# Low halves of the output-projection weights formed by a negated ScalarE copy and an accumulating GpSimd DMA

A Trainium2 kernel in raw Bass, reviewed for correctness before it was run.

## The reference

~~~python
import math
import jax, jax.numpy as jnp
from jax import lax
import numpy as np
D_MODEL = 2048
BATCH = 1
SEQ = 256
DEPTH = 1
HEAD_DIM = 128
N_HEAD_SLOTS = 8
DILATED_GROUPS = ((128, 1), (512, 4), (2048, 16))
N_GROUPS = len(DILATED_GROUPS)
ATTN_WIDTH = N_HEAD_SLOTS * HEAD_DIM
POOL_WINDOWS = (2, 4, 8, 16)
N_POOL_GROUPS = len(POOL_WINDOWS)
POOL_WIDTH = D_MODEL // 2
POOL_GROUP = POOL_WIDTH // N_POOL_GROUPS
N_BRANCHES = 2
SPLIT_SIZES = (N_GROUPS * ATTN_WIDTH,
               N_GROUPS * ATTN_WIDTH,
               N_GROUPS * ATTN_WIDTH,
               ATTN_WIDTH,
               POOL_WIDTH,
               POOL_WIDTH,
               N_BRANCHES * D_MODEL)
IN_WIDTH = sum(SPLIT_SIZES)
DEEPNORM_ALPHA = (2.0 * DEPTH) ** 0.25
DEEPNORM_BETA = (8.0 * DEPTH) ** -0.25
LN_EPS = 1e-5
NEG_INF = -1e30
kernel_name = "hybrid_dilated_attn_pool_gated_deepnorm"
def layer_norm(x, gamma, beta):
    xf = x.astype(jnp.float32)
    mu = jnp.mean(xf, axis=-1, keepdims=True)
    var = jnp.mean(jnp.square(xf - mu), axis=-1, keepdims=True)
    y = (xf - mu) * lax.rsqrt(var + LN_EPS) * gamma.astype(jnp.float32) + beta.astype(jnp.float32)
    return y.astype(x.dtype)
def dilated_window_attention(q, k, v, window, dilation):
    B, S, H, hd = q.shape
    steps = window // dilation
    span = steps * dilation
    Sp = -(-S // span) * span
    L = Sp // dilation
    nb = L // steps
    def to_blocks(t):
        t = jnp.pad(t, ((0, 0), (0, Sp - S), (0, 0), (0, 0)))
        t = t.reshape(B, L, dilation, H, hd).transpose(0, 2, 1, 3, 4)
        return t.reshape(B, dilation, nb, steps, H, hd)
    def with_prev(t):
        prev = jnp.pad(t[:, :, :-1], ((0, 0), (0, 0), (1, 0), (0, 0), (0, 0), (0, 0)))
        return jnp.concatenate([prev, t], axis=3)
    qb = to_blocks(q)
    kb = with_prev(to_blocks(k))
    vb = with_prev(to_blocks(v))
    scores = jnp.einsum('brnqhd,brnkhd->brnhqk', qb, kb,
                        preferred_element_type=jnp.float32) * (hd ** -0.5)
    qi = np.arange(steps)[:, None]
    kj = np.arange(2 * steps)[None, :]
    dist = steps + qi - kj
    blk = np.arange(nb)[:, None, None]
    mask = (dist >= 0) & (dist <= steps) & ((blk > 0) | (kj >= steps))[...]
    scores = jnp.where(jnp.asarray(mask)[None, None, :, None], scores, NEG_INF)
    m = jnp.max(scores, axis=-1, keepdims=True)
    e = jnp.exp(scores - m)
    den = jnp.sum(e, axis=-1)
    o = jnp.einsum('brnhqk,brnkhd->brnqhd', e.astype(v.dtype), vb,
                   preferred_element_type=jnp.float32)
    o = o / jnp.transpose(den, (0, 1, 2, 4, 3))[..., None]
    lse = m[..., 0] + jnp.log(den)
    o = o.reshape(B, dilation, L, H, hd).transpose(0, 2, 1, 3, 4).reshape(B, Sp, H, hd)[:, :S]
    lse = jnp.transpose(lse, (0, 1, 2, 4, 3)).reshape(B, dilation, L, H)
    lse = lse.transpose(0, 2, 1, 3).reshape(B, Sp, H)[:, :S]
    return o, lse
def causal_pool_mixer(u, w_pool, pool_scale):
    B, S, _ = u.shape
    uf = u.astype(jnp.float32)
    c = jnp.concatenate([jnp.zeros((B, 1, POOL_WIDTH), jnp.float32), jnp.cumsum(uf, axis=1)], axis=1)
    hi = np.arange(1, S + 1)
    outs = []
    for g, w in enumerate(POOL_WINDOWS):
        lo = np.maximum(hi - w, 0)
        cnt = np.minimum(hi, w).astype(np.float32)
        sl = slice(g * POOL_GROUP, (g + 1) * POOL_GROUP)
        window_sum = jnp.take(c[..., sl], hi, axis=1) - jnp.take(c[..., sl], lo, axis=1)
        outs.append(window_sum / jnp.asarray(cnt)[None, :, None] - uf[..., sl])
    p = jnp.stack(outs, axis=2).astype(u.dtype)
    y = jnp.einsum('bsgc,gcd->bsgd', p, w_pool).reshape(B, S, POOL_WIDTH)
    return y * pool_scale
def hybrid_layer(x, w_in, b_gate, w_pool, pool_scale, w_proj_attn, w_proj_pool, w_out, ln_gamma, ln_beta):
    B, S, _ = x.shape
    h = jnp.einsum('bsd,de->bse', x, w_in)
    idx = list(np.cumsum(SPLIT_SIZES)[:-1])
    q, k, v, z_attn, u_pool, z_pool, g_pre = jnp.split(h, idx, axis=-1)
    q = q.reshape(B, S, N_GROUPS, N_HEAD_SLOTS, HEAD_DIM)
    k = k.reshape(B, S, N_GROUPS, N_HEAD_SLOTS, HEAD_DIM)
    v = v.reshape(B, S, N_GROUPS, N_HEAD_SLOTS, HEAD_DIM)
    outs, lses = [], []
    for g, (window, dilation) in enumerate(DILATED_GROUPS):
        o_g, lse_g = dilated_window_attention(q[:, :, g], k[:, :, g], v[:, :, g], window, dilation)
        outs.append(o_g)
        lses.append(lse_g)
    wts = jax.nn.softmax(jnp.stack(lses, axis=0), axis=0)
    o = jnp.sum(wts[..., None] * jnp.stack(outs, axis=0), axis=0).reshape(B, S, ATTN_WIDTH)
    y_attn = o.astype(x.dtype) * jax.nn.silu(z_attn)
    y_pool = causal_pool_mixer(u_pool, w_pool, pool_scale) * jax.nn.silu(z_pool)
    gates = jax.nn.sigmoid((g_pre + b_gate).astype(jnp.float32)).astype(x.dtype)
    g_attn, g_pool = jnp.split(gates, 2, axis=-1)
    merged = g_attn * jnp.einsum('bsc,cd->bsd', y_attn, w_proj_attn) \
        + g_pool * jnp.einsum('bsc,cd->bsd', y_pool, w_proj_pool)
    out = jnp.einsum('bsd,de->bse', merged, w_out)
    return layer_norm(DEEPNORM_ALPHA * x + out, ln_gamma, ln_beta)
def setup_inputs(seed: int = 0) -> dict:
    key = jax.random.key(seed)
    ks = jax.random.split(key, 11)
    f32 = jnp.float32
    x = jax.random.normal(ks[0], (BATCH, SEQ, D_MODEL), f32)
    w_in = jax.random.normal(ks[1], (DEPTH, D_MODEL, IN_WIDTH), f32) * D_MODEL ** -0.5
    b_gate = jax.random.normal(ks[2], (DEPTH, N_BRANCHES * D_MODEL), f32) * 0.02
    w_pool = jax.random.normal(ks[3], (DEPTH, N_POOL_GROUPS, POOL_GROUP, POOL_GROUP), f32) * POOL_GROUP ** -0.5
    pool_scale = 1.0 + 0.02 * jax.random.normal(ks[4], (DEPTH, POOL_WIDTH), f32)
    w_proj_attn = jax.random.normal(ks[5], (DEPTH, ATTN_WIDTH, D_MODEL), f32) * ATTN_WIDTH ** -0.5 * DEEPNORM_BETA
    w_proj_pool = jax.random.normal(ks[6], (DEPTH, POOL_WIDTH, D_MODEL), f32) * POOL_WIDTH ** -0.5 * DEEPNORM_BETA
    w_out = jax.random.normal(ks[7], (DEPTH, D_MODEL, D_MODEL), f32) * D_MODEL ** -0.5 * DEEPNORM_BETA
    ln_gamma = 1.0 + 0.02 * jax.random.normal(ks[8], (DEPTH, D_MODEL), f32)
    ln_beta = 0.02 * jax.random.normal(ks[9], (DEPTH, D_MODEL), f32)
    return {"x": x, "w_in": w_in, "b_gate": b_gate, "w_pool": w_pool, "pool_scale": pool_scale,
            "w_proj_attn": w_proj_attn, "w_proj_pool": w_proj_pool, "w_out": w_out,
            "ln_gamma": ln_gamma, "ln_beta": ln_beta}
def reference(x, w_in, b_gate, w_pool, pool_scale, w_proj_attn, w_proj_pool, w_out, ln_gamma, ln_beta):
    for layer in range(DEPTH):
        x = hybrid_layer(x, w_in[layer], b_gate[layer], w_pool[layer], pool_scale[layer],
                         w_proj_attn[layer], w_proj_pool[layer], w_out[layer],
                         ln_gamma[layer], ln_beta[layer])
    return x
_drawn_inputs = setup_inputs
def setup_inputs(seed=0):
    import zlib
    import numpy as np
    out = dict(_drawn_inputs(seed))
    spreads = {}
    factors = {'b_gate': 8.0,
     'pool_scale': 8.0,
     'w_proj_attn': 3.109,
     'ln_gamma': 2.862,
     'ln_beta': 2.783}
    for name, (base, spread) in spreads.items():
        noise = np.random.default_rng([zlib.crc32(name.encode()), seed]).standard_normal(out[name].shape)
        drawn = base * np.exp(spread * noise) if base else spread * noise
        out[name] = __import__('jax').numpy.asarray(drawn.astype(out[name].dtype))
    for name, factor in factors.items():
        out[name] = (out[name] * factor).astype(out[name].dtype)
    return out
~~~

## The kernel before

This version passed the check below.

Parts that the change does not touch are left out, as marked.

~~~python
from contextlib import ExitStack
import numpy as np
import concourse.bass as bass
from concourse import mybir
F32 = mybir.dt.float32
F32R = mybir.dt.float32r
ALU = mybir.AluOpType
ACT = mybir.ActivationFunctionType
P = 128
SEQ = 256
D_MODEL = 2048
HEADS = 8
HEAD_DIM = 128
DILATED = ((128, 1), (512, 4), (2048, 16))
GROUPS = len(DILATED)
POOL_WINDOWS = (2, 4, 8, 16)
POOL_GROUP = 256
POOL_WIDTH = D_MODEL // 2
POOL_TILES = POOL_WIDTH // P
POOL_STEPS = 4
POOL_COEFS = POOL_STEPS + 1
LN_EPS = 1e-5
ALPHA = 2.0 ** 0.25
SCALE = HEAD_DIM ** -0.5
NEG_INF = -1e30
TT = SEQ // P
KT = D_MODEL // P
OT = D_MODEL // P
HALF = KT // 2
CHUNK = KT * P
RING = 3
AHEAD = 2
WARM_UP = 8
PIECES = tuple((k, k + 1) for k in range(4)) + tuple((k, k + 2) for k in range(4, KT, 2))
ABREAST = RING
SIDE_BY_SIDE = 7
PIECE_COLS = SEQ + ABREAST * P
A_STEPS, A_CHUNKS = HEADS, 12
B_STEPS, B_CHUNKS = 4, 12
A_BANKED = A_CHUNKS - GROUPS
POOL_MAP = A_STEPS * A_CHUNKS
B_FIRST = POOL_MAP + 1
C_FIRST = B_FIRST + B_STEPS * B_CHUNKS
CHUNKS = C_FIRST + OT
BLOCK = 512
ROWS = 5
BLOCKS = D_MODEL // BLOCK
BLOCK_CHUNKS = OT // BLOCKS
BLOCK_KT = KT // BLOCK_CHUNKS
FROM = 1
V_FIRST, Z_ATTN, U_POOL, Z_POOL = 6, 9, 10, 11
SCORES_AFTER, SOFTMAX_SUM, PT_AFTER, PT_SPLIT = 6, 7, 8, 9
assert V_FIRST % RING == 0 and GROUPS == RING
S0 = GROUPS * P
THIRD = 512 + GROUPS * SEQ
S1 = GROUPS * SEQ
PTW = SEQ + P
PAD = 16
# ... lines 59 to 64 left out
def layer_kernel(nc, first_d, x_d, stream_d, bias_d, scale_d, gamma_d, rows_d, row_kind_d, ident_d, mask_d,
                 coef_d, inv_d, beta_d, out_d):
    with ExitStack() as ctx:
        def sem(name):
            return ctx.enter_context(nc.semaphore(name))
        def psum(name, shape):
            return ctx.enter_context(nc.psum_tensor(name, shape, F32))
        arena = ctx.enter_context(nc.sbuf_tensor("arena", [P, 206 * 256], F32))
# ... lines 73 to 81 left out
        at, (xt, w_raw, w_hi, w_lo, ident, coef, gate_bias, half_bias, pool_scale,
             nmax, smax, den, rden, stats, mv, rstd, shift_parts, shift,
             row_kind) = place(base, [
                 ("xt", [KT, 2, SEQ], F32R),
                 ("w_raw", [RING, CHUNK], F32), ("w_hi", [RING, CHUNK], F32R),
                 ("w_lo", [RING, CHUNK], F32R), ("ident", [P], F32),
                 ("coef", [POOL_TILES * POOL_COEFS], F32), ("gate_bias", [2 * OT], F32),
                 ("half_bias", [2 * OT], F32), ("pool_scale", [POOL_TILES], F32),
                 ("nmax", [8], F32), ("smax", [8], F32), ("den", [8], F32), ("rden", [8], F32),
                 ("stats", [TT, 2 * BLOCKS, 6], F32), ("mv", [TT, 8], F32), ("rstd", [8], F32),
# ... lines 92 to 117 left out
        end_b, (yp, merged) = place(at_phase, [
            ("yp", [POOL_TILES, 2, SEQ], F32R), ("merged", [OT, 2, SEQ], F32R)])
        _, (yp_f,) = place(end_b - 2 * 2 * SEQ * 4, [("yp_f", [2, 2 * SEQ], F32)])
        _, (res,) = place(at_p, [("res", [TT, D_MODEL], F32)])
# ... lines 122 to 137 left out
        def block_sum(c, t):
            return (value_ps, mixed_ps)[t] if c % 2 == 0 else attn_ps[:, (2 + t) * 512:(3 + t) * 512]
        HALF_BLOCK = BLOCK // 2
        def last_sum(h):
            return attn_ps[:, 3 * 512:3 * 512 + HALF_BLOCK] if h == 0 else mixed_ps[:, 0:HALF_BLOCK]
        def norm_shift(c):
            return attn_ps[:, c * 512:(c + 1) * 512] if c < 2 else proj_ps[:, c - 2, :]
        piece_landed = [sem(f"piece_landed{q}") for q in range(len(PIECES))]
        consts_landed = sem("consts_landed")
        tail_landed = sem("tail_landed")
        piece_hi_done = sem("piece_hi_done")
        piece_lo_done = sem("piece_lo_done")
        raw_landed = [sem(f"raw_landed{s}") for s in range(RING)]
        zeros_ready = sem("zeros_ready")
        x_hi_done = sem("x_hi_done")
        x_lo_done = sem("x_lo_done")
        hi_split = sem("hi_split")
        lo_split = sem("lo_split")
        chunk_done = sem("chunk_done")
        act_evac = sem("act_evac")
        tanh_done = sem("tanh_done")
        proj_free = sem("proj_free")
        bias_ready = sem("bias_ready")
        qk_split = sem("qk_split")
        scores_ready = sem("scores_ready")
        max_ready = sem("max_ready")
        exp_done = sem("exp_done")
        probs_ready = sem("probs_ready")
        v_hi_done = sem("v_hi_done")
        v_split = sem("v_split")
        pt_ready = sem("pt_ready")
        pt_hi_done = sem("pt_hi_done")
        pt_split = sem("pt_split")
        mixed_ready = sem("mixed_ready")
        mixed_corr_done = sem("mixed_corr_done")
        mixed_free = sem("mixed_free")
        y_split = sem("y_split")
# ... lines 175 to 189 left out
        std_ready = sem("std_ready")
        shift_ready = sem("shift_ready")
        out_ready = sem("out_ready")
        out_landed = sem("out_landed")
        N_CONSTS = 6
        CONSTS = 16 * N_CONSTS
        block = ctx.enter_context(nc.Block())
        def piece_cols(q):
            return slice(PIECES[q][0] * P, PIECES[q][1] * P)
        def piece_raw(q):
            return first_raw[:, PIECES[q][0] * PIECE_COLS:PIECES[q][1] * PIECE_COLS]
        def piece_x(q):
            before, upto = PIECES[q]
            return piece_raw(q)[:, 0:(upto - before) * SEQ].rearrange("p (k s) -> p k s", s=SEQ)
        def piece_w(q):
            before, upto = PIECES[q]
            return piece_raw(q)[:, (upto - before) * SEQ:(upto - before) * PIECE_COLS].rearrange(
                "p (n c) -> p n c", n=ABREAST)
        def landed(eng, n, j, i, per):
            eng.wait_ge(raw_landed[(n + j) % RING], 16 * ((n + j) // RING) + i * (16 * per // RING))
        @block.sync
        def _(sp):
            def load(slot, chunk):
                sp.dma_start(w_raw[:, slot, :], stream_d[chunk, :, :]).then_inc(raw_landed[slot], 16)
            for q, (before, upto) in enumerate(PIECES):
                lies = slice(P * before * PIECE_COLS, P * upto * PIECE_COLS)
                sp.dma_start(piece_raw(q), first_d[lies].rearrange("(p c) -> p c", p=P)).then_inc(piece_landed[q], 16)
            for slot in range(RING):
                load(slot, RING + slot)
            for dst, src in ((mask[:, :], mask_d), (ident[:, :], ident_d), (coef[:, :], coef_d),
                             (gate_bias[:, :], bias_d), (pool_scale[:, :], scale_d), (inv[:, :, :], inv_d)):
                sp.dma_start(dst, src).then_inc(consts_landed, 16)
            whole = (CHUNKS - RING) // RING
            with sp.Fori(1, whole) as i:
                for j in range(RING):
                    sp.wait_ge(lo_split, i * (2 * RING) + 2 * (j + 1))
                    sp.dma_start(w_raw[:, j, :],
                                 stream_d[bass.ds(i * RING + (RING + j), 1), :, :]
                                 .rearrange("a p n -> (a p) n")).then_inc(raw_landed[j], 16)
            for n in range(RING * (whole + 1), CHUNKS):
                sp.wait_ge(lo_split, 2 * (n - RING + 1))
                load(n % RING, n)
            for n in range(TT * BLOCKS):
                sp.wait_ge(out_ready, n + 1)
                t, cols = n // BLOCKS, slice(n % BLOCKS * BLOCK, (n % BLOCKS + 1) * BLOCK)
                sp.dma_start(out_d[t, :, cols], res[:, t, cols]).then_inc(out_landed, 16)
            sp.wait_ge(out_landed, 16 * TT * BLOCKS)
        @block.tensor
        def _(pe):
            mm, turn = nc.tensor.matmul, nc.tensor.transpose
            ring_hi = w_hi[:, :, :].rearrange("p r c -> p (r c)")
            ring_lo = w_lo[:, :, :].rearrange("p r c -> p (r c)")
            def product(out, a_hi, a_lo, b_hi, b_lo, first=True, last=True):
                mm(out, a_hi, b_hi, start=first, stop=False)
                mm(out, a_hi, b_lo, start=False, stop=False)
                return mm(out, a_lo, b_hi, start=False, stop=last)
            def k_tile(bank, tile, slot, k, first, last):
                cols = slice(k * P, (k + 1) * P)
                mm(bank, w_hi[:, slot, cols], tile.rearrange("p a s -> p (a s)"), start=first, stop=False)
                return mm(bank[:, SEQ:2 * SEQ], w_lo[:, slot, cols], tile[:, 0, :], start=False, stop=last)
            def chunk(n, j, i, per, moving):
                slot = (n + j) % RING
                for half in range(2):
                    pe.wait_ge(lo_split, 2 * (n + j) + half + 1 + i * (2 * per))
                    for k in range(half * HALF, (half + 1) * HALF):
                        bank, tile, first, last = moving(k)
                        done = k_tile(bank, tile, slot, k, first, last)
                done.then_inc(chunk_done, 1)
            def next_bank(n, j, i):
# ... lines 259 to 261 left out
            def first_bank(n):
                return proj_ps[:, n, :] if n < 2 else attn_ps[:, 0:512]
            def first_part(n, q):
                pe.wait_ge(x_lo_done, q + 1)
# ... lines 266 to 277 left out
            def scores(i):
# ... lines 279 to 281 left out
                for g in range(GROUPS):
                    out = (attn_ps[:, 0:512] if g < 2 else attn_ps[:, THIRD:THIRD + 2 * P]).rearrange(
                        "p (a c) -> p a c", a=2)
                    cols = slice(g * P, (g + 1) * P) if g < 2 else q
                    mm(out[:, :, cols], q_hi[:, g, q], keys[:, g, :, 0:P], start=True, stop=False)
                    mm(out[:, 1, cols], q_lo[:, g, q], keys[:, g, 0, 0:P], start=False, stop=True)
# ... lines 288 to 304 left out
            def values(j, i):
                n = V_FIRST + j
                pe.wait_ge(lo_split, 2 * n + 2 + i * (2 * A_CHUNKS))
                if j == 0:
                    pe.wait_ge(v_split, FROM + i * TT)
# ... lines 310 to 338 left out
            def head(i, first):
                for j in range(A_CHUNKS):
# ... lines 341 to 343 left out
                    elif V_FIRST <= j < V_FIRST + GROUPS:
                        values(j - V_FIRST, i)
                    else:
                        chunk(0, j, i, A_CHUNKS, from_x(j % 2))
                    if not (first and j < ABREAST - 1):
# ... lines 349 to 355 left out
            with pe.Fori(1, A_STEPS) as i:
                head(i, False)
            pe.wait_ge(lo_split, 2 * POOL_MAP + 2)
            pe.wait_ge(pool_split, POOL_TILES)
            slot = POOL_MAP % RING
            for g in range(POOL_TILES // 2):
                for m in range(2):
                    for kk in range(2):
                        cols = slice((g * 2 + kk) * POOL_GROUP + m * P, (g * 2 + kk) * POOL_GROUP + (m + 1) * P)
                        last = product(attn_ps[:, g * 512 + m * SEQ:g * 512 + (m + 1) * SEQ],
                                       w_hi[:, slot, cols], w_lo[:, slot, cols],
                                       p_hi[:, 2 * g + kk, :], p_lo[:, 2 * g + kk, :],
                                       first=(kk == 0), last=(kk == 1))
                last.then_inc(pool_ready if g < POOL_TILES // 2 - 1 else chunk_done, 1)
            next_bank(B_FIRST, 0, 0)
            def from_y(k):
                bank, kk = k // HALF, k % HALF
                return (attn_ps[:, bank * 512:(bank + 1) * 512], (ya, yp)[bank][:, kk, :, :],
                        kk == 0, kk == HALF - 1)
            with pe.Fori(0, B_STEPS) as i:
                for j in range(B_CHUNKS):
                    bank = (B_FIRST + j) % 2
                    if j % 3 < 2:
                        chunk(B_FIRST, j, i, B_CHUNKS, from_x(bank))
                    else:
                        pe.wait_ge(y_split, HEADS)
                        pe.wait_ge(yp_split, POOL_TILES // 2)
                        chunk(B_FIRST, j, i, B_CHUNKS, from_y)
                    next_bank(B_FIRST, j, i)
            def out_weights(n, part):
                return (last_hi, last_lo)[part][:, :] if n == CHUNKS - 1 else (w_hi, w_lo)[part][:, n % RING, :]
            def out_products(n, kk, t):
                c, k = (n - C_FIRST) // BLOCK_CHUNKS, (n - C_FIRST) % BLOCK_CHUNKS * BLOCK_KT + kk
                cols, tokens = slice(kk * BLOCK, (kk + 1) * BLOCK), slice(t * P, (t + 1) * P)
                if k == 0 and c >= 2:
                    pe.wait_ge(rows_added, TT * (c - 2) + t + 1)
                return product(block_sum(c, t)[:, :], merged[:, k, 0, tokens], merged[:, k, 1, tokens],
                               out_weights(n, 0)[:, cols], out_weights(n, 1)[:, cols], k == 0, k == KT - 1)
            pe.wait_ge(merged_split, OT - 1)
            for n in range(C_FIRST, CHUNKS - BLOCK_CHUNKS):
                if n == C_FIRST + BLOCK_CHUNKS - 1:
                    pe.wait_ge(merged_split, OT)
                for kk in range(BLOCK_KT):
                    if kk % 2 == 0:
                        pe.wait_ge(lo_split, 2 * n + kk // 2 + 1)
                    for t in range(TT):
                        done = out_products(n, kk, t)
                done.then_inc(chunk_done, 1)
            for n in range(CHUNKS - BLOCK_CHUNKS, CHUNKS):
                for kk in range(BLOCK_KT):
                    if kk % 2 == 0:
                        pe.wait_ge(lo_split, 2 * n + kk // 2 + 1)
                    done = out_products(n, kk, 0)
            done.then_inc(first_rows_done, 1)
            for h in range(2):
                pe.wait_ge(rows_added, (TT + 2, TT * 3)[h])
                for k in range(KT):
                    n, kk = CHUNKS - BLOCK_CHUNKS + k // BLOCK_KT, k % BLOCK_KT
                    cols = slice(kk * BLOCK + h * HALF_BLOCK, kk * BLOCK + (h + 1) * HALF_BLOCK)
                    done = product(last_sum(h), merged[:, k, 0, P:SEQ], merged[:, k, 1, P:SEQ],
                                   out_weights(n, 0)[:, cols], out_weights(n, 1)[:, cols], k == 0, k == KT - 1)
                done.then_inc(last_rows_done, 1)
            pe.wait_ge(shift_ready, 1)
            turn(value_ps[0:ROWS, 0:P], shift_parts[:, 1, 0:ROWS], ident[:, :]).then_inc(row_turned, 1)
            pe.wait_ge(rows_split, 1)
            pe.wait_ge(shift_rows_ready, 1)
            for c in range(1, BLOCKS):
                mm(norm_shift(c)[:, :], shift_rows[0:ROWS, 1, :], row_parts[0:ROWS, c * BLOCK:(c + 1) * BLOCK],
                   start=True, stop=True).then_inc(norm_shift_ready, 1)
        @block.scalar
        def _(act):
            activation = nc.scalar.activation
            def hi_part(slot, half):
                cols = slice(half * HALF * P, (half + 1) * HALF * P)
                activation(w_hi[:, slot, cols], w_raw[:, slot, cols], ACT.Copy).then_inc(hi_split, 1)
            def split_hi(n, j, i, per):
                landed(act, n, j, i, per)
                if n or j >= RING or per:
                    act.wait_ge(chunk_done, FROM + n + j - AHEAD + i * per)
                for half in range(2):
                    hi_part((n + j) % RING, half)
            def correction(n, j, i, per, pair=False, apart=False):
                act.wait_ge(chunk_done, FROM + n + j + 1 + i * per)
                if pair:
                    act.wait_ge(proj_free, FROM + banked(n, j) - 2 + i * banked_per(n))
                    activation(corr_pair[:, :, :], proj_pair[:, :, SEQ:2 * SEQ], ACT.Copy).then_inc(act_evac, 1)
                else:
                    b = (n + j) % 2
                    source = attn_ps[:, SEQ:2 * SEQ] if apart else proj_ps[:, b, SEQ:2 * SEQ]
                    activation(corr[:, b, :], source, ACT.Copy).then_inc(act_evac, 1)
                act.wait_ge(proj_free, FROM + banked(n, j) + i * banked_per(n))
            for q, (before, upto) in enumerate(PIECES):
                act.wait_ge(piece_landed[q], 16)
                activation(xt[:, before:upto, 0, :], piece_x(q), ACT.Copy).then_inc(x_hi_done, 1)
                hi = activation(w_hi[:, 0:ABREAST, piece_cols(q)], piece_w(q), ACT.Copy)
                hi.then_inc(piece_hi_done, 1)
            act.sem_inc(hi_split, 2 * ABREAST)
            def exp_probs(i):
                act.wait_ge(max_ready, i + 1)
                for t, cols in ((0, slice(0, S0)), (1, slice(S0, S0 + S1))):
                    activation(s_sb[:, cols], s_sb[:, cols], ACT.Exp, bias=nmax[:, t:t + 1], scale=SCALE,
                               accum_out=den[:, t:t + 1]).then_inc(exp_done, 1)
            def v_hi_parts(i):
                act.wait_ge(chunk_done, FROM + V_FIRST + GROUPS + i * A_CHUNKS)
                for t in range(TT):
                    activation(v_hi[:, t, :], v_ps[t][:, :], ACT.Copy).then_inc(v_hi_done, 1)
            def head(i, first):
                for j in range(A_CHUNKS):
                    if j == SOFTMAX_SUM:
                        exp_probs(i)
                    if j == PT_SPLIT:
                        for g in range(GROUPS):
                            act.wait_ge(pt_ready, i * GROUPS + g + 1)
                            activation(pt[:, g, 0, :], attn_ps[:, g * 512:g * 512 + PTW],
                                       ACT.Copy).then_inc(pt_hi_done, 1)
                    if not first or j > 0:
                        split_hi(0, j + AHEAD, i, A_CHUNKS)
                    if j == V_FIRST + GROUPS - 1:
                        v_hi_parts(i)
# ... lines 475 to 478 left out
                    if j in (Z_ATTN, Z_POOL):
                        act.wait_ge(proj_free, FROM + banked(0, j) + 1 + i * A_BANKED)
                        z = int(j == Z_POOL)
                        activation(th_gate[:, z, :], gate_f[:, z, :], ACT.Tanh, scale=0.5).then_inc(tanh_done, 1)
                act.wait_ge(mixed_ready, i + 1)
                activation(mixed_corr[:, :], mixed_ps[:, SEQ:2 * SEQ], ACT.Copy).then_inc(mixed_corr_done, 1)
            head(0, True)
            with act.Fori(1, A_STEPS) as i:
                head(i, False)
            split_hi(POOL_MAP, AHEAD, 0, 0)
            act.wait_ge(chunk_done, FROM + POOL_MAP + 1)
            act.dma_start(res[:, :, :], x_d).then_inc(tail_landed, 16)
            for g in range(POOL_TILES // 2):
                act.wait_ge(yp_f_ready, g + 1)
                activation(yp[:, 2 * g:2 * g + 2, 0, :],
                           yp_f[:, g % 2, :].rearrange("p (m s) -> p m s", m=2), ACT.Copy).then_inc(yp_hi_done, 1)
            act.wait_ge(bias_ready, 1)
            with act.Fori(0, B_STEPS) as i:
                for j in range(B_CHUNKS):
                    split_hi(B_FIRST, j + AHEAD, i, B_CHUNKS)
                    correction(B_FIRST, j, i, B_CHUNKS, pair=j % 3 == 2)
                    if j % 3 < 2:
                        act.wait_ge(proj_free, FROM + banked(B_FIRST, j) + 1 + i * B_CHUNKS)
                        activation(th_gate[:, j % 3, :], gate_f[:, j % 3, :], ACT.Tanh,
                                   bias=half_bias[:, bass.ds(i * 4 + ((j % 3) * OT + j // 3), 1)],
                                   scale=0.5).then_inc(tanh_done, 1)
            act.wait_ge(chunk_done, FROM + C_FIRST)
            act.dma_start(gamma[:, :], gamma_d).then_inc(tail_landed, 16)
            act.dma_start(beta[:, :], beta_d).then_inc(tail_landed, 16)
            act.dma_start(rows[0:ROWS, :], rows_d).then_inc(tail_landed, 16)
            act.dma_start(row_kind[0:ROWS, 0:2], row_kind_d).then_inc(tail_landed, 16)
            whole = (OT - AHEAD) // RING
            with act.Fori(0, whole) as i:
                for j in range(RING):
                    split_hi(C_FIRST, j + AHEAD, i, RING)
            for e in range(whole * RING + AHEAD, OT - 1):
                split_hi(C_FIRST, e, 0, 0)
            landed(act, CHUNKS - 1, 0, 0, 0)
            for half in range(2):
                cols = slice(half * HALF * P, (half + 1) * HALF * P)
                activation(last_hi[:, cols], w_raw[:, (CHUNKS - 1) % RING, cols], ACT.Copy).then_inc(hi_split, 1)
            activation(rstd[:, 4:5], ident[:, 0:1], ACT.Sqrt)
            for t in range(TT):
                act.wait_ge(var_ready, t + 1)
                activation(rstd[:, t:t + 1], mv[:, t, 2:3], ACT.Sqrt).then_inc(std_ready, 1)
            act.wait_ge(row_turned, 1)
            activation(shift_rows[0:ROWS, 1, :], value_ps[0:ROWS, 0:P], ACT.Copy).then_inc(shift_rows_ready, 1)
        @block.vector
        def _(dve):
            tt, ts = nc.vector.tensor_tensor, nc.vector.tensor_scalar
            stt, copy = nc.vector.scalar_tensor_tensor, nc.vector.tensor_copy
            class Chain:
                count, per, i = 0, 0, 0
                def ready(self):
                    dve.wait_ge(vec, self.count + (self.i * self.per if self.per else 0))
                def add(self, ins):
                    ins.then_inc(vec, 1)
                    self.count += 1
                def link(self, ins):
                    self.add(ins)
                    self.ready()
            chain = Chain()
            for counted in (proj_free, pt_split, v_split, mixed_free):
                dve.sem_inc(counted, FROM)
            def lo_part(slot, half):
                cols = slice(half * HALF * P, (half + 1) * HALF * P)
                tt(w_lo[:, slot, cols], w_raw[:, slot, cols], w_hi[:, slot, cols].bitcast(F32),
                   ALU.subtract).then_inc(lo_split, 1)
            def split_lo(n, j, i, per):
                slot = (n + j) % RING
                for half in range(2):
                    dve.wait_ge(hi_split, 2 * (n + j) + half + 1 + i * (2 * per))
                    lo_part(slot, half)
            def halves_summed(dst, n, j, i, apart=False):
                dve.wait_ge(act_evac, banked(n, j) + 1 + i * banked_per(n))
                source = attn_ps[:, 0:SEQ] if apart else proj_ps[:, (n + j) % 2, 0:SEQ]
                tt(dst, source, corr[:, (n + j) % 2, :], ALU.add).then_inc(proj_free, 1)
            def freed(n, j, i):
                dve.wait_ge(proj_free, FROM + banked(n, j) + 1 + i * banked_per(n))
            nc.vector.memset(zeros[:, :].bitcast(F32), 0.0).then_inc(zeros_ready, 1)
            for q, (before, upto) in enumerate(PIECES):
# ... lines 560 to 562 left out
                dve.wait_ge(piece_hi_done, q + 1)
                tt(w_lo[:, 0:ABREAST, piece_cols(q)], piece_w(q),
                   w_hi[:, 0:ABREAST, piece_cols(q)].bitcast(F32), ALU.subtract).then_inc(piece_lo_done, 1)
            dve.sem_inc(lo_split, 2 * ABREAST)
            for pad in (u_pad, pool_a, pool_b):
                chain.add(nc.vector.memset(pad[:, 0:PAD], 0.0))
            chain.ready()
            def sigmoid(z, count, i, per):
                dve.wait_ge(tanh_done, count + i * per)
                chain.link(ts(gate[:, z, :], th_gate[:, z, :], 0.5, 0.5, ALU.mult, ALU.add))
            def masked_max(i):
                dve.wait_ge(scores_ready, i + 1)
                dve.wait_ge(consts_landed, CONSTS)
                chain.add(tt(s_sb[:, 0:2 * P], attn_ps[:, 2 * P:4 * P], mask[:, 0:2 * P], ALU.add))
                chain.link(tt(s_sb[:, 2 * P:S0], attn_ps[:, THIRD + P:THIRD + 2 * P], mask[:, 2 * P:S0], ALU.add))
                chain.add(nc.vector.memset(smax[:, 4:6], 0.0))
                for n, at, cols, rest in ((0, 0, slice(0, 2 * P), s_sb), (2, THIRD, slice(2 * P, S0), s_sb),
                                          (1, 512, slice(S0, S0 + S1), mask)):
                    chain.add(nc.vector.tensor_tensor_reduce(
                        s_sb[:, cols], attn_ps[:, at:at + cols.stop - cols.start], rest[:, cols], 1.0,
                        -3.0e38, ALU.add, ALU.max, smax[:, n:n + 1]))
                chain.ready()
                chain.link(tt(smax[:, 0:1], smax[:, 0:1], smax[:, 2:3], ALU.max))
                ts(nmax[:, 0:2], smax[:, 0:2], -SCALE, None, ALU.mult).then_inc(max_ready, 1)
            def normalise(i):
                dve.wait_ge(exp_done, i * 2 + 2)
                chain.link(nc.vector.reciprocal(rden[:, 0:2], den[:, 0:2]))
                for t, cols in ((0, slice(0, S0)), (1, slice(S0, S0 + S1))):
                    ts(s_sb[:, cols], s_sb[:, cols], rden[:, t:t + 1], None, ALU.mult).then_inc(probs_ready, 1)
            def pool(h):
                src = u_pad
                for k, dst in enumerate((pool_a, pool_b, pool_a, pool_b)):
                    back = PAD - 2 ** k
                    chain.link(stt(out=dst[:, PAD:PAD + SEQ], in0=src[:, back:back + SEQ],
                                   scalar=coef[:, bass.ds(h * POOL_COEFS + k, 1)],
                                   in1=src[:, PAD:PAD + SEQ], op0=ALU.mult, op1=ALU.add))
                    src = dst
                chain.link(tt(pool_a[:, PAD:2 * PAD], src[:, PAD:2 * PAD], tile_of(inv, h), ALU.mult))
# ... lines 601 to 614 left out
            def head(i, first):
# ... lines 616 to 655 left out
                dve.wait_ge(mixed_corr_done, i + 1)
                tt(mixed_f[:, :], mixed_ps[:, 0:SEQ], mixed_corr[:, :], ALU.add).then_inc(mixed_free, 1)
                dve.wait_ge(mixed_free, FROM + i + 1)
                chain.link(tt(mixed_f[:, :], mixed_f[:, :], silu_za[:, :], ALU.mult))
# ... lines 660 to 686 left out
            with dve.Fori(0, B_STEPS) as i:
                chain.i, chain.per = i, per_b
                for j in range(B_CHUNKS):
                    split_lo(B_FIRST, j + AHEAD, i, B_CHUNKS)
                    tanhs = 2 * A_STEPS + j // 3 * 2
                    if j % 3 < 2:
                        if j % 3 == 1:
                            sigmoid(0, tanhs + 1, i, 2 * B_STEPS)
                        halves_summed(gate_f[:, j % 3, :], B_FIRST, j, i)
                    else:
                        sigmoid(1, tanhs + 2, i, 2 * B_STEPS)
                        dve.wait_ge(act_evac, banked(B_FIRST, j) + 1 + i * B_CHUNKS)
                        tt(pair_f[:, :, :], proj_pair[:, :, 0:SEQ], corr_pair[:, :, :],
                           ALU.add).then_inc(proj_free, 1)
                        freed(B_FIRST, j, i)
                        chain.link(tt(pair_f[:, :, :], pair_f[:, :, :], gate[:, :, :], ALU.mult))
                        chain.link(tt(sum_f[:, :], pair_f[:, 0, :], pair_f[:, 1, :], ALU.add))
                        split(sum_f[:, :], merged, i * 4 + j // 3, merged_split)
            assert chain.count - start_b == per_b, chain.count - start_b
            chain.count, chain.per = start_b + per_b * B_STEPS, 0
            def add_rows(c, t):
                at = res[:, t, c * BLOCK:(c + 1) * BLOCK]
                stt(out=at, in0=at, scalar=ALPHA, in1=block_sum(c, t)[:, :],
                    op0=ALU.mult, op1=ALU.add).then_inc(rows_added, 1)
            def statistics(c, t):
                dve.wait_ge(rows_added, TT * c + t + 1)
                chain.add(nc.vector.bn_stats(stats[:, t, c, :], res[:, t, c * BLOCK:(c + 1) * BLOCK]))
            def times_gamma(c, t):
                at = res[:, t, c * BLOCK:(c + 1) * BLOCK]
                chain.add(tt(at, at, gamma[:, c * BLOCK:(c + 1) * BLOCK], ALU.mult))
            def last_half(h):
                cols = slice((BLOCKS - 1) * BLOCK + h * HALF_BLOCK, (BLOCKS - 1) * BLOCK + (h + 1) * HALF_BLOCK)
                at = res[:, 1, cols]
                dve.wait_ge(last_rows_done, h + 1)
                stt(out=at, in0=at, scalar=ALPHA, in1=last_sum(h), op0=ALU.mult, op1=ALU.add).then_inc(rows_added, 1)
                dve.wait_ge(rows_added, TT * (BLOCKS - 1) + 1 + h + 1)
                chain.add(nc.vector.bn_stats(stats[:, 1, BLOCKS - 1 + h, :], at))
                if h == 1:
                    variance(1)
                chain.ready()
                chain.add(tt(at, at, gamma[:, cols], ALU.mult))
            def variance(t):
                chain.ready()
                chain.link(nc.vector.bn_aggr(mv[:, t, 0:2], stats[:, t, 0:BLOCKS + t, :].rearrange("p a s -> p (a s)")))
                ts(mv[:, t, 2:3], mv[:, t, 1:2], LN_EPS, None, ALU.add).then_inc(var_ready, 1)
            def token_rstd(t):
                dve.wait_ge(std_ready, t + 1)
                chain.add(nc.vector.reciprocal(rstd[:, 2 + t:3 + t], rstd[:, t:t + 1]))
            def token_shift(t, parts):
                chain.ready()
                for out in (shift[:, t:t + 1], shift_parts[:, t, 0:1].bitcast(F32R),
                            shift_parts[:, t, 1:2].bitcast(F32R))[0:3 if parts else 1]:
                    chain.add(stt(out=out, in0=mv[:, t, 0:1], scalar=-1.0, in1=rstd[:, 2 + t:3 + t],
                                  op0=ALU.mult, op1=ALU.mult))
                chain.ready()
            def normalise_here(t, c):
                cols = slice(c * BLOCK, (c + 1) * BLOCK)
                at = res[:, t, cols]
                chain.link(stt(out=shifted[:, c % 2, :], in0=gamma[:, cols], scalar=shift[:, t:t + 1],
                               in1=beta[:, cols], op0=ALU.mult, op1=ALU.add))
                stt(out=at, in0=at, scalar=rstd[:, 2 + t:3 + t], in1=shifted[:, c % 2, :],
                    op0=ALU.mult, op1=ALU.add).then_inc(out_ready, 1)
            def normalise_rows(t, c):
                dve.wait_ge(norm_shift_ready, c)
                at = res[:, t, c * BLOCK:(c + 1) * BLOCK]
                stt(out=at, in0=at, scalar=rstd[:, 2 + t:3 + t], in1=norm_shift(c)[:, :],
                    op0=ALU.mult, op1=ALU.add).then_inc(out_ready, 1)
            def split_rows():
                chain.link(copy(rows_hi[0:ROWS, :].bitcast(F32R), rows[0:ROWS, :]))
                chain.link(ts(rows_signed[0:ROWS, :], rows_hi[0:ROWS, :], row_kind[0:ROWS, 1:2], None, ALU.mult))
                stt(out=row_parts[0:ROWS, :], in0=rows[0:ROWS, :], scalar=row_kind[0:ROWS, 0:1],
                    in1=rows_signed[0:ROWS, :], op0=ALU.mult, op1=ALU.add).then_inc(rows_split, 1)
            chain.link(nc.vector.memset(shift_parts[:, :, :], 1.0))
            for e in range(OT - 1):
                if e + AHEAD < OT - 1:
                    split_lo(C_FIRST, e + AHEAD, 0, 0)
                if e + AHEAD == OT - 1:
                    for half in range(2):
                        cols = slice(half * HALF * P, (half + 1) * HALF * P)
                        dve.wait_ge(hi_split, 2 * (CHUNKS - 1) + half + 1)
                        tt(last_lo[:, cols], w_raw[:, (CHUNKS - 1) % RING, cols], last_hi[:, cols].bitcast(F32),
                           ALU.subtract).then_inc(lo_split, 1)
                if e % BLOCK_CHUNKS == BLOCK_CHUNKS - 1:
                    c = e // BLOCK_CHUNKS
                    dve.wait_ge(chunk_done, FROM + C_FIRST + e + 1)
                    dve.wait_ge(tail_landed, 16 * 5)
                    for t in range(TT):
                        add_rows(c, t)
                    for t in range(TT):
                        statistics(c, t)
                    chain.ready()
                    for t in range(TT):
                        times_gamma(c, t)
                    if c == 0:
# ... lines 781 to 822 left out
def _stream(w_in, w_pool, w_proj_attn, w_proj_pool, w_out):
# ... lines 824 to 826 left out
    gates = z_pool + POOL_TILES
    stream = np.empty((CHUNKS, P, CHUNK), np.float32)
    n = 0
    for h in range(HEADS):
# ... lines 831 to 853 left out
def kernel(x, w_in, b_gate, w_pool, pool_scale, w_proj_attn, w_proj_pool, w_out, ln_gamma, ln_beta):
# ... lines 855 to 879 left out
    args = [nc.dram_tensor(k, v.shape, mybir.dt.from_np(v.dtype), kind="ExternalInput").ap()
            for k, v in arrays.items()]
    args.append(nc.dram_tensor("out_rows", (TT, P, D_MODEL), F32, kind="ExternalOutput").ap())
# ... lines 883 to 886 left out
~~~

## The change

In the last phase the vector engine no longer computes the low part of each streamed output-projection chunk. ScalarE writes the rounded negative of the raw weights into `w_lo`, and a GpSimd DMA then adds the raw weights to it, which leaves raw minus high. Two new semaphores, `negative_done` and `lo_summed`, carry the hand-over. A helper `parts_ready` picks the right wait for the weight loader and for the matmuls, so VectorE is free for the residual and layer-norm work.

~~~diff
--- before.py
+++ after.py
@@ -152,8 +152,10 @@
         x_hi_done = sem("x_hi_done")
         x_lo_done = sem("x_lo_done")
         hi_split = sem("hi_split")
         lo_split = sem("lo_split")
+        negative_done = sem("negative_done")
+        lo_summed = sem("lo_summed")
         chunk_done = sem("chunk_done")
         act_evac = sem("act_evac")
         tanh_done = sem("tanh_done")
         proj_free = sem("proj_free")
@@ -204,8 +206,14 @@
         def piece_w(q):
             before, upto = PIECES[q]
             return piece_raw(q)[:, (upto - before) * SEQ:(upto - before) * PIECE_COLS].rearrange(
                 "p (n c) -> p n c", n=ABREAST)
+        SUMMED = C_FIRST + AHEAD
+        def parts_ready(eng, n, half):
+            if SUMMED <= n < CHUNKS - 1:
+                eng.wait_ge(lo_summed, 16 * (n - SUMMED + 1))
+            else:
+                eng.wait_ge(lo_split, 2 * min(n, SUMMED) + half + 1)
         def landed(eng, n, j, i, per):
             eng.wait_ge(raw_landed[(n + j) % RING], 16 * ((n + j) // RING) + i * (16 * per // RING))
         @block.sync
         def _(sp):
@@ -218,17 +226,17 @@
                 load(slot, RING + slot)
             for dst, src in ((mask[:, :], mask_d), (ident[:, :], ident_d), (coef[:, :], coef_d),
                              (gate_bias[:, :], bias_d), (pool_scale[:, :], scale_d), (inv[:, :, :], inv_d)):
                 sp.dma_start(dst, src).then_inc(consts_landed, 16)
-            whole = (CHUNKS - RING) // RING
+            whole = (SUMMED - 1) // RING
             with sp.Fori(1, whole) as i:
                 for j in range(RING):
                     sp.wait_ge(lo_split, i * (2 * RING) + 2 * (j + 1))
                     sp.dma_start(w_raw[:, j, :],
                                  stream_d[bass.ds(i * RING + (RING + j), 1), :, :]
                                  .rearrange("a p n -> (a p) n")).then_inc(raw_landed[j], 16)
             for n in range(RING * (whole + 1), CHUNKS):
-                sp.wait_ge(lo_split, 2 * (n - RING + 1))
+                parts_ready(sp, n - RING, 1)
                 load(n % RING, n)
             for n in range(TT * BLOCKS):
                 sp.wait_ge(out_ready, n + 1)
                 t, cols = n // BLOCKS, slice(n % BLOCKS * BLOCK, (n % BLOCKS + 1) * BLOCK)
@@ -396,16 +404,16 @@
                 if n == C_FIRST + BLOCK_CHUNKS - 1:
                     pe.wait_ge(merged_split, OT)
                 for kk in range(BLOCK_KT):
                     if kk % 2 == 0:
-                        pe.wait_ge(lo_split, 2 * n + kk // 2 + 1)
+                        parts_ready(pe, n, kk // 2)
                     for t in range(TT):
                         done = out_products(n, kk, t)
                 done.then_inc(chunk_done, 1)
             for n in range(CHUNKS - BLOCK_CHUNKS, CHUNKS):
                 for kk in range(BLOCK_KT):
                     if kk % 2 == 0:
-                        pe.wait_ge(lo_split, 2 * n + kk // 2 + 1)
+                        parts_ready(pe, n, kk // 2)
                     done = out_products(n, kk, 0)
             done.then_inc(first_rows_done, 1)
             for h in range(2):
                 pe.wait_ge(rows_added, (TT + 2, TT * 3)[h])
@@ -433,8 +441,10 @@
                 if n or j >= RING or per:
                     act.wait_ge(chunk_done, FROM + n + j - AHEAD + i * per)
                 for half in range(2):
                     hi_part((n + j) % RING, half)
+            def negative_part(slot):
+                activation(w_lo[:, slot, :], w_raw[:, slot, :], ACT.Copy, scale=-1.0).then_inc(negative_done, 1)
             def correction(n, j, i, per, pair=False, apart=False):
                 act.wait_ge(chunk_done, FROM + n + j + 1 + i * per)
                 if pair:
                     act.wait_ge(proj_free, FROM + banked(n, j) - 2 + i * banked_per(n))
@@ -510,10 +520,12 @@
             whole = (OT - AHEAD) // RING
             with act.Fori(0, whole) as i:
                 for j in range(RING):
                     split_hi(C_FIRST, j + AHEAD, i, RING)
+                    negative_part((C_FIRST + j + AHEAD) % RING)
             for e in range(whole * RING + AHEAD, OT - 1):
                 split_hi(C_FIRST, e, 0, 0)
+                negative_part((C_FIRST + e) % RING)
             landed(act, CHUNKS - 1, 0, 0, 0)
             for half in range(2):
                 cols = slice(half * HALF * P, (half + 1) * HALF * P)
                 activation(last_hi[:, cols], w_raw[:, (CHUNKS - 1) % RING, cols], ACT.Copy).then_inc(hi_split, 1)
@@ -522,8 +534,15 @@
                 act.wait_ge(var_ready, t + 1)
                 activation(rstd[:, t:t + 1], mv[:, t, 2:3], ACT.Sqrt).then_inc(std_ready, 1)
             act.wait_ge(row_turned, 1)
             activation(shift_rows[0:ROWS, 1, :], value_ps[0:ROWS, 0:P], ACT.Copy).then_inc(shift_rows_ready, 1)
+        @block.gpsimd
+        def _(pool):
+            for e in range(OT - 1 - AHEAD):
+                slot = (C_FIRST + e + AHEAD) % RING
+                pool.wait_ge(negative_done, e + 1)
+                pool.dma_start(w_lo[:, slot, :], w_raw[:, slot, :], accum_op=ALU.add).then_inc(lo_summed, 16)
+                pool.wait_ge(lo_summed, 16 * (e + 1))
         @block.vector
         def _(dve):
             tt, ts = nc.vector.tensor_tensor, nc.vector.tensor_scalar
             stt, copy = nc.vector.scalar_tensor_tensor, nc.vector.tensor_copy
@@ -757,10 +776,8 @@
                 stt(out=row_parts[0:ROWS, :], in0=rows[0:ROWS, :], scalar=row_kind[0:ROWS, 0:1],
                     in1=rows_signed[0:ROWS, :], op0=ALU.mult, op1=ALU.add).then_inc(rows_split, 1)
             chain.link(nc.vector.memset(shift_parts[:, :, :], 1.0))
             for e in range(OT - 1):
-                if e + AHEAD < OT - 1:
-                    split_lo(C_FIRST, e + AHEAD, 0, 0)
                 if e + AHEAD == OT - 1:
                     for half in range(2):
                         cols = slice(half * HALF * P, (half + 1) * HALF * P)
                         dve.wait_ge(hi_split, 2 * (CHUNKS - 1) + half + 1)
~~~

## The check

The check is the build for the chip, then a run in the instruction-level simulator with its race detector on. The run must end, and the outputs must be finite and agree with the reference within bounds. The ways it can end:

A. it passes
B. a data race: two accesses to the same memory (SBUF, PSUM or DRAM) that nothing orders, a PSUM bank conflict among them
C. a semaphore race: a wait that different increments can meet, or an increment or clear that is not ordered with a wait and can change what the wait sees
D. deadlock or hang: instructions wait on each other for ever, whether the build finds the cycle, the simulator stops, or the run times out
E. NaN or inf turns up in an output or on the way
F. wrong values: finite, but they differ from the reference by more than the check allows
G. a read of memory that was never written or still holds another tile's data, or an access out of bounds
H. the build refuses the kernel: no space, an operand or instruction that the hardware rules do not allow, or a check of the builder such as low-precision accumulation
I. the chip stops the program with an error

## The review, before the run

**Constants.** `POOL_MAP` = 96, `B_FIRST` = 97, `C_FIRST` = 145, `CHUNKS` = 161 and `SUMMED` = 147. The new path covers chunks 147 to 159, which is 13 chunks. Chunk 160 keeps `last_hi` and `last_lo`.

**`lo_split` counts.**
- VectorE splits chunks 0 to 146, giving 294, and then the two halves of chunk 160, giving 295 and 296.
- For n = 160, `2 * min(n, SUMMED) + half + 1` is 295 and 296. For n = 145 and 146 it is the old value. Safe.

**`negative_done` and `lo_summed` counts.**
- The ScalarE loop runs 4 trips of 3 chunks (147 to 158), and the remainder loop adds chunk 159. That is 13 increments.
- GpSimd runs `range(OT - 1 - AHEAD)`, also 13, with slot `(147 + e) % 3`. In the ScalarE loop the slot does not depend on `i`, because each trip advances by RING.
- `pool.wait_ge(lo_summed, 16 * (e + 1))` keeps one DMA in flight, so no partial count from a later DMA can meet an earlier wait. Safe.

**Loader.** `whole` is now 48. The loop loads chunks 6 to 146 and its last wait is 288. The tail then covers 147 to 160:
- Chunks 147 to 149 wait for `lo_split` 290, 292 and 294.
- Chunk 150 waits for `lo_summed` 16, and chunk 160 waits for 176, the sum of chunk 157. No chunk is skipped or loaded twice.

**`w_raw` reuse.** `lo_summed` follows the DMA's read, which follows `negative_done`. The two `hi_part` reads precede the negative copy on ScalarE. Nobody now waits on `hi_split` for these chunks, so this rests on in-order completion within ScalarE. The passing version already needs that: VectorE waits for `2 * (n + j) + half + 1`, a count that identifies a half only if ScalarE's increments arrive in order. The same argument covers the PE's reads of `w_hi`.

**`w_lo` reuse.** `negative_part` comes after the `chunk_done` wait in `split_hi`, which means chunk n-3 is finished on the PE. The PE had itself waited for that slot's previous writer, VectorE or the DMA. Chunk 159 needs only chunk 156 done. Chunks 157 to 159 stay resident for the second token half and nothing overwrites them.

**Deadlock.** Load, high part, negative copy, DMA and matmul form a forward chain. Each stage looks back at most to chunk n-3. VectorE no longer forms low parts until chunk 160, and its residual adds still wait on `chunk_done`. No cycle.

**Uninitialised reads.** The negative copy fills the whole slot that the DMA reads and adds to. `w_lo` and `w_raw` rows have equal shape, 2048 words per partition.

**VectorE ordering after the removal.** Everything it writes in this phase, apart from the unchanged `shift_parts` memset, now follows the `chunk_done` wait at e = 3. `last_lo` still follows `hi_split` at 321 and 322. The `chain` counts never included `split_lo`.

**Numerics.** `w_lo` is F32R, so `scale=-1.0` stores the negative of the same rounded value as `w_hi` if rounding is symmetric in sign. Adding raw in fp32 gives raw minus high, rounded on the write, which matches the VectorE subtract.

**Least trust.** The doubtful line is `pool.dma_start(w_lo[:, slot, :], w_raw[:, slot, :], accum_op=ALU.add)`. It goes from F32 to F32R, so it both casts and accumulates. The Trainium skill's "DMA: Bandwidth & Descriptors" allows each on the GpSimd path and counts any float32r destination as a cast, but does not speak of the two together.
- If the builder forbids the pair, or counts F32R as low-precision accumulation, the build stops.
- If the source were rounded before the add, the low half would become zero and some precision would be lost.
- Nothing in the code shows either, and the row length is within the 2048-element accumulate limit of that page.

Chances: A 60, B 6, C 2, D 3, E 1, F 9, G 1, H 17, I 1.

Forecast: A

## The result

The version passed the check. It also gave the right result on a Trainium2 chip.

## An earlier try

An earlier version of this change failed with a semaphore race:

~~~text
SemaphoreRace: Pool (I-2901) increments semaphore 121:lo_split from 294 to 296 and is not ordered after SP (I-3976)'s wait for it >= 294, which can be met by DVE (I-3805) (incremented it to 293), DVE (I-3809) (incremented it to 294) and also by this update: on hardware the wait may pass after either.
~~~

From that version to this one:

~~~diff
--- before.py
+++ after.py
@@ -201,41 +201,47 @@
         def piece_raw(q):
             return first_raw[:, PIECES[q][0] * PIECE_COLS:PIECES[q][1] * PIECE_COLS]
         def piece_x(q):
             before, upto = PIECES[q]
             return piece_raw(q)[:, 0:(upto - before) * SEQ].rearrange("p (k s) -> p k s", s=SEQ)
         def piece_w(q):
             before, upto = PIECES[q]
             return piece_raw(q)[:, (upto - before) * SEQ:(upto - before) * PIECE_COLS].rearrange(
                 "p (n c) -> p n c", n=ABREAST)
+        SUMMED = C_FIRST + AHEAD
+        def parts_ready(eng, n, half):
+            if SUMMED <= n < CHUNKS - 1:
+                eng.wait_ge(lo_summed, 16 * (n - SUMMED + 1))
+            else:
+                eng.wait_ge(lo_split, 2 * min(n, SUMMED) + half + 1)
         def landed(eng, n, j, i, per):
             eng.wait_ge(raw_landed[(n + j) % RING], 16 * ((n + j) // RING) + i * (16 * per // RING))
         @block.sync
         def _(sp):
             def load(slot, chunk):
                 sp.dma_start(w_raw[:, slot, :], stream_d[chunk, :, :]).then_inc(raw_landed[slot], 16)
             for q, (before, upto) in enumerate(PIECES):
                 lies = slice(P * before * PIECE_COLS, P * upto * PIECE_COLS)
                 sp.dma_start(piece_raw(q), first_d[lies].rearrange("(p c) -> p c", p=P)).then_inc(piece_landed[q], 16)
             for slot in range(RING):
                 load(slot, RING + slot)
             for dst, src in ((mask[:, :], mask_d), (ident[:, :], ident_d), (coef[:, :], coef_d),
                              (gate_bias[:, :], bias_d), (pool_scale[:, :], scale_d), (inv[:, :, :], inv_d)):
                 sp.dma_start(dst, src).then_inc(consts_landed, 16)
-            whole = (CHUNKS - RING) // RING
+            whole = (SUMMED - 1) // RING
             with sp.Fori(1, whole) as i:
                 for j in range(RING):
                     sp.wait_ge(lo_split, i * (2 * RING) + 2 * (j + 1))
                     sp.dma_start(w_raw[:, j, :],
                                  stream_d[bass.ds(i * RING + (RING + j), 1), :, :]
                                  .rearrange("a p n -> (a p) n")).then_inc(raw_landed[j], 16)
             for n in range(RING * (whole + 1), CHUNKS):
-                sp.wait_ge(lo_split, 2 * (n - RING + 1))
+                parts_ready(sp, n - RING, 1)
                 load(n % RING, n)
             for n in range(TT * BLOCKS):
                 sp.wait_ge(out_ready, n + 1)
                 t, cols = n // BLOCKS, slice(n % BLOCKS * BLOCK, (n % BLOCKS + 1) * BLOCK)
                 sp.dma_start(out_d[t, :, cols], res[:, t, cols]).then_inc(out_landed, 16)
             sp.wait_ge(out_landed, 16 * TT * BLOCKS)
         @block.tensor
         def _(pe):
             mm, turn = nc.tensor.matmul, nc.tensor.transpose
@@ -393,26 +399,26 @@
                     pe.wait_ge(rows_added, TT * (c - 2) + t + 1)
                 return product(block_sum(c, t)[:, :], merged[:, k, 0, tokens], merged[:, k, 1, tokens],
                                out_weights(n, 0)[:, cols], out_weights(n, 1)[:, cols], k == 0, k == KT - 1)
             pe.wait_ge(merged_split, OT - 1)
             for n in range(C_FIRST, CHUNKS - BLOCK_CHUNKS):
                 if n == C_FIRST + BLOCK_CHUNKS - 1:
                     pe.wait_ge(merged_split, OT)
                 for kk in range(BLOCK_KT):
                     if kk % 2 == 0:
-                        pe.wait_ge(lo_split, 2 * n + kk // 2 + 1)
+                        parts_ready(pe, n, kk // 2)
                     for t in range(TT):
                         done = out_products(n, kk, t)
                 done.then_inc(chunk_done, 1)
             for n in range(CHUNKS - BLOCK_CHUNKS, CHUNKS):
                 for kk in range(BLOCK_KT):
                     if kk % 2 == 0:
-                        pe.wait_ge(lo_split, 2 * n + kk // 2 + 1)
+                        parts_ready(pe, n, kk // 2)
                     done = out_products(n, kk, 0)
             done.then_inc(first_rows_done, 1)
             for h in range(2):
                 pe.wait_ge(rows_added, (TT + 2, TT * 3)[h])
                 for k in range(KT):
                     n, kk = CHUNKS - BLOCK_CHUNKS + k // BLOCK_KT, k % BLOCK_KT
                     cols = slice(kk * BLOCK + h * HALF_BLOCK, kk * BLOCK + (h + 1) * HALF_BLOCK)
                     done = product(last_sum(h), merged[:, k, 0, P:SEQ], merged[:, k, 1, P:SEQ],
                                    out_weights(n, 0)[:, cols], out_weights(n, 1)[:, cols], k == 0, k == KT - 1)
@@ -530,19 +536,18 @@
             act.wait_ge(row_turned, 1)
             activation(shift_rows[0:ROWS, 1, :], value_ps[0:ROWS, 0:P], ACT.Copy).then_inc(shift_rows_ready, 1)
         @block.gpsimd
         def _(pool):
             for e in range(OT - 1 - AHEAD):
                 slot = (C_FIRST + e + AHEAD) % RING
                 pool.wait_ge(negative_done, e + 1)
                 pool.dma_start(w_lo[:, slot, :], w_raw[:, slot, :], accum_op=ALU.add).then_inc(lo_summed, 16)
                 pool.wait_ge(lo_summed, 16 * (e + 1))
-                pool.sem_inc(lo_split, 2)
         @block.vector
         def _(dve):
             tt, ts = nc.vector.tensor_tensor, nc.vector.tensor_scalar
             stt, copy = nc.vector.scalar_tensor_tensor, nc.vector.tensor_copy
             class Chain:
                 count, per, i = 0, 0, 0
                 def ready(self):
                     dve.wait_ge(vec, self.count + (self.i * self.per if self.per else 0))
                 def add(self, ins):
@@ -767,19 +772,18 @@
                     op0=ALU.mult, op1=ALU.add).then_inc(out_ready, 1)
             def split_rows():
                 chain.link(copy(rows_hi[0:ROWS, :].bitcast(F32R), rows[0:ROWS, :]))
                 chain.link(ts(rows_signed[0:ROWS, :], rows_hi[0:ROWS, :], row_kind[0:ROWS, 1:2], None, ALU.mult))
                 stt(out=row_parts[0:ROWS, :], in0=rows[0:ROWS, :], scalar=row_kind[0:ROWS, 0:1],
                     in1=rows_signed[0:ROWS, :], op0=ALU.mult, op1=ALU.add).then_inc(rows_split, 1)
             chain.link(nc.vector.memset(shift_parts[:, :, :], 1.0))
             for e in range(OT - 1):
                 if e + AHEAD == OT - 1:
-                    dve.wait_ge(lo_split, 2 * (CHUNKS - 1))
                     for half in range(2):
                         cols = slice(half * HALF * P, (half + 1) * HALF * P)
                         dve.wait_ge(hi_split, 2 * (CHUNKS - 1) + half + 1)
                         tt(last_lo[:, cols], w_raw[:, (CHUNKS - 1) % RING, cols], last_hi[:, cols].bitcast(F32),
                            ALU.subtract).then_inc(lo_split, 1)
                 if e % BLOCK_CHUNKS == BLOCK_CHUNKS - 1:
                     c = e // BLOCK_CHUNKS
                     dve.wait_ge(chunk_done, FROM + C_FIRST + e + 1)
                     dve.wait_ge(tail_landed, 16 * 5)
~~~

## Which parts matter

Each of these was run through the same check:

- the change without its part at lines 526 to 762 (from `@block.vector`) of the kernel before: failed with a data race ("RaceCondition: Single-core race (core 0) / WRITE(w_lo_52) without proper synchronization with prior op WRITE(w_lo_52) which is Activation instruction #552, but this WRITE is only synchronized with Activation instructions through #550. / Prior Instruction I-2888 : ACT Activation out=[dt.float32r@w_lo_52_set:[[6144, 128], [1, 2048]]] in=[dt.float32@w_raw_50_set:[[6144, 128], [1, 2048]], 0, -1, 0] func=ActivationFunctionType.Copy  update:S[negative_done]++1")

## Why

Chunks 147 to 159 now pass through four agents, and each hand-over is a counted semaphore.

**`lo_split` has one producer again.**
- VectorE takes it to 294 for chunks 0 to 146, then to 295 and 296 for chunk 160.
- The earlier try also raised it from GpSimd with `pool.sem_inc(lo_split, 2)`, and the check refused that. By count, the loader's wait for 294 guarded the load of chunk 149 into slot 2, which held chunk 146.
- The negative copy of chunk 147 needs that chunk's raw data and chunk 144 finished on the PE. It does not need VectorE's split of chunk 146.
- GpSimd's +2 could therefore carry the count from 292 to 294 while VectorE was still to read that slot. The message names this: the wait "can be met by" two DVE increments "and also by this update".
- The later wait `dve.wait_ge(lo_split, 2 * (CHUNKS - 1))` in that try guarded only the last chunk and did not help.

**`lo_summed` has ordered producers.** `pool.wait_ge(lo_summed, 16 * (e + 1))` keeps one accumulating DMA in flight, so 16 more always means one more whole chunk. Without it, partial counts of a later DMA could meet an earlier wait (not run).

**`w_lo` is written twice per chunk, and both writes are ordered.**
- `negative_part` follows the `chunk_done` wait in `split_hi`, so the PE has finished chunk n-3 in that slot.
- The DMA follows `pool.wait_ge(negative_done, e + 1)`.
- The PE reads after `eng.wait_ge(lo_summed, 16 * (n - SUMMED + 1))`.
- The run without the part from `@block.vector` shows the cost of a missing link. That part holds the GpSimd block and the removal of `split_lo`. Without it, the negative copy (scale -1, `update:S[negative_done]++1`) met another write of `w_lo` that did not wait for it. `hi_split` says nothing about the negative copy, so VectorE's split cannot stay as it was.

**`w_hi` and `w_raw` hang on ScalarE's order.** For these chunks no wait on `hi_split` stands any longer between the high copies and the PE or the loader. They rely on both `hi_part` calls preceding `negative_part` on ScalarE, then on `negative_done` and `lo_summed`. The detector accepted that chain.

**The numbers in the waits fit the new split of work.**
- `whole = (SUMMED - 1) // RING` is 48, so the loader's loop ends at chunk 146 with a wait for 288.
- With the old bound, the loop would wait for 296 to load chunk 150. VectorE reaches 296 only after chunk 160, which the same loader brings later, so the run would hang (not run).
- `2 * min(n, SUMMED) + half + 1` gives 295 and 296 for chunk 160. The old expression would ask for 321 and 322 and hang (not run).

**Values.** ScalarE stores the rounded negative, and the DMA adds the raw weights to it. The build accepted an accumulating DMA from F32 to F32R, and the outputs agreed in the simulator and on the chip.

**Not settled.** The bound of the check is not shown, so a pass does not prove each low half equal to VectorE's subtraction. A low half of zero might still fit within the bound. No timing is shown, so nothing says whether VectorE's freed time helped.

## On a chip

A simulator pass leaves open how the chip's DMA rounds when it accumulates F32 into F32R, and whether another access of the same bytes ever lands between its read and its write; the Trainium skill's "DMA: Bandwidth & Descriptors" says nothing holds the bytes in between. For the second, the code allows no other access: one such DMA is in flight at a time, after the `negative_done` wait and before the `lo_summed` wait for its chunk passes. For the first, the only evidence is the right result reported from a Trainium2 chip, within a bound that is not shown.

## The review in hindsight

The forecast was right. The steps that decided it were the counts: `lo_split` ending at 294 before chunk 160, 13 increments of `negative_done` against 13 trips on GpSimd, and the loader's switch to `lo_summed` at the load of chunk 150. The chain from `hi_part` through `negative_done` and `lo_summed` closed the reuse of `w_raw` and the PE's reads of `w_hi`, and the check agreed.

The review gave C 2, and the check found no semaphore race. Its note that the self-wait "keeps one DMA in flight, so no partial count from a later DMA can meet an earlier wait" is the reason `lo_summed` holds. It did not say why a second semaphore was needed at all. The earlier try shows that sharing `lo_split` between VectorE and GpSimd was one way to fail.

The doubt about `accum_op=ALU.add` from F32 to F32R was fair. The skill page allows each feature on the GpSimd path and does not speak of the pair, and the 17 for H reflected that. The build accepted it. The remark that a source rounded first would leave the low half zero remains open.

## What to carry to other kernels

When part of a sequence of work moves to another engine, give the new producer its own semaphore, unless neither producer's increments can meet a wait in place of the other's. Then recompute every wait past the switch, loop bounds included, because the old semaphore no longer counts the moved work. If a buffer gets a new first writer, remove the old writer or order it after the new one, since the old semaphore says nothing about a write added after its increment. Where DMAs share a semaphore and a wait is meant for one of them rather than for the total, check that one is in flight at a time, so that a full count means a whole transfer.
